# A change to a kernel

A Trainium2 kernel in Tile for eight cores. Each change is traced through the code before it is run; then its result is given, and at the end why.

## The inputs

From the reference program:

~~~python
D_MODEL = 1024
BATCH = 1
SEQ = 1024
DEPTH = 2
N_A_LAYERS = DEPTH // 2
N_B_LAYERS = DEPTH - N_A_LAYERS
A_HEADS = 16
A_HEAD_DIM = D_MODEL // A_HEADS
A_QKV_WIDTH = 3 * A_HEADS * A_HEAD_DIM
Q_BLOCK = 128
B_GROUPS = ((128, 1), (512, 4), (2048, 16))
B_N_GROUPS = len(B_GROUPS)
B_HEADS_PER_GROUP = 8
B_HEAD_DIM = 64
B_WINDOW_STEPS = 128
B_Q_WIDTH = B_N_GROUPS * B_HEADS_PER_GROUP * B_HEAD_DIM
B_OUT_WIDTH = B_HEADS_PER_GROUP * B_HEAD_DIM
B_KV_WIDTH = 2 * B_Q_WIDTH
ALIBI_TOTAL_HEADS = B_N_GROUPS * B_HEADS_PER_GROUP
D_FF = 2816
CONV_WIDTH = 3
RMS_EPS = 1e-6
kernel_name = "yoco_fox_dilated_convffn_hybrid"
_drawn_inputs = setup_float32
def setup_float32(seed: int = 0) -> dict:
    key = jax.random.key(0)
    ks = jax.random.split(key, 16)
    f32 = jnp.float32
    def nrm(k, shape, fan_in):
        return jax.random.normal(k, shape, f32) * (fan_in ** -0.5)
    def gain(k, shape):
        return 1.0 + 0.05 * jax.random.normal(k, shape, f32)
    return {
        "x": jax.random.normal(ks[0], (BATCH, SEQ, D_MODEL), f32),
        "a_w_in": nrm(ks[1], (N_A_LAYERS, D_MODEL, A_QKV_WIDTH + A_HEADS), D_MODEL),
        "a_b_f": 2.0 + 0.1 * jax.random.normal(ks[2], (N_A_LAYERS, A_HEADS), f32),
        "a_w_out": nrm(ks[3], (N_A_LAYERS, A_HEADS * A_HEAD_DIM, D_MODEL), A_HEADS * A_HEAD_DIM),
        "b_w_q": nrm(ks[4], (N_B_LAYERS, D_MODEL, B_Q_WIDTH), D_MODEL),
        "b_w_out": nrm(ks[5], (N_B_LAYERS, B_OUT_WIDTH, D_MODEL), B_OUT_WIDTH),
        "kv_norm_g": gain(ks[6], (D_MODEL,)),
        "w_kv": nrm(ks[7], (D_MODEL, B_KV_WIDTH), D_MODEL),
        "mix_norm_g": gain(ks[8], (DEPTH, D_MODEL)),
        "ffn_norm_g": gain(ks[9], (DEPTH, D_MODEL)),
        "ffn_w_up": nrm(ks[10], (DEPTH, D_MODEL, 2 * D_FF), D_MODEL),
        "ffn_conv_w": nrm(ks[11], (DEPTH, CONV_WIDTH, 2 * D_FF), CONV_WIDTH),
        "ffn_conv_b": 0.02 * jax.random.normal(ks[12], (DEPTH, 2 * D_FF), f32),
        "ffn_w_down": nrm(ks[13], (DEPTH, D_FF, D_MODEL), D_FF),
        "final_norm_g": gain(ks[14], (D_MODEL,)),
    }
def setup_float32(seed=0):
    import zlib
    import numpy as np
    out = dict(_drawn_inputs(seed))
    spreads = {}
    factors = {'kv_norm_g': 3.212, 'ffn_conv_b': 2.865}
    for name, (base, spread) in spreads.items():
        noise = np.random.default_rng([zlib.crc32(name.encode()), seed]).standard_normal(out[name].shape)
        drawn = base * np.exp(spread * noise) if base else spread * noise
        out[name] = __import__('jax').numpy.asarray(drawn.astype(out[name].dtype))
    for name, factor in factors.items():
        out[name] = (out[name] * factor).astype(out[name].dtype)
    return out
def setup_inputs():
    return {k: jnp.asarray(v).astype(jnp.bfloat16) for k, v in setup_float32(0).items()}
~~~

## The kernel

This version passes the check below. Parts that the changes do not touch are left out, as marked.

~~~python
import numpy as np
import ml_dtypes
import concourse.bass as bass
import concourse.tile as tile
from concourse import mybir
RG = [list(range(8))]
BF = mybir.dt.bfloat16
F32 = mybir.dt.float32
ACT = mybir.ActivationFunctionType
ALU = mybir.AluOpType
AX = mybir.AxisListType
NEG = -1e30
# ... lines 13 to 38 left out
def _mask_table():
# ... lines 40 to 50 left out
    for r in range(4):
        halo = j >= 4 * i + r
        cols += [halo, own1, prev1, own2, prev2]
    ok = np.concatenate(cols, axis=1)
    return np.where(ok, 0.0, NEG).astype(ml_dtypes.bfloat16)
def kernel(tc, ins, outs):
    nc = tc.nc
    out = outs[0]
    mm = nc.tensor.matmul
    V, S, G = nc.vector, nc.scalar, nc.gpsimd
    ident_d = nc.inline_tensor(np.eye(128, dtype=np.float32).astype(ml_dtypes.bfloat16), name="ident_c")
# ... lines 62 to 69 stand in the diff
    alibi_d = nc.inline_tensor(_alibi_table(), name="alibi_c")
    mask_d = nc.inline_tensor(_mask_table(), name="mask_c")
    pid = nc.partition_id(engines=[mybir.EngineType.SP, mybir.EngineType.Activation])
    from contextlib import ExitStack
    with ExitStack() as es:
        es.enter_context(tc.manual_schedule(engines={mybir.EngineType.SP, mybir.EngineType.PE, mybir.EngineType.Activation, mybir.EngineType.DVE}))
        cp = es.enter_context(tc.sbuf_pool(name="consts", bufs=1))
        wp = es.enter_context(tc.sbuf_pool(name="wts", bufs=1))
        ap_ = es.enter_context(tc.sbuf_pool(name="acts", bufs=1))
        sp = es.enter_context(tc.sbuf_pool(name="small", bufs=4))
# ... lines 80 to 90 stand in the diff
        nc.scalar.dma_start(out=gains[:, 0, :], in_=ins["mix_norm_g"][0].rearrange("(k p) -> p k", p=128))
        for t in range(1, 4):
            load_x(t)
        nc.sync.dma_start(out=w_in[:, :, 256:384], in_=wi[:, :, bass.ds(pid * 128 + 2048, 128)])
        nc.sync.dma_start(out=w_in[:, :, 384:386], in_=wi[:, :, bass.ds(pid * 2 + 3072, 2)])
        for j in range(2):
            nc.sync.dma_start(out=w_in[:, :, 128 * j:128 * j + 128], in_=wi[:, :, bass.ds(pid * 128 + 1024 * j, 128)])
        bft = cp.tile([128, 2], BF, name="bft")
# ... lines 99 to 116 stand in the diff
            cws = ins["ffn_conv_w"][l].rearrange("t (w c) -> c w t", w=2)
            cbs = ins["ffn_conv_b"][l].rearrange("(w c) -> c w", w=2)
            for ct in range(3):
                n = 128 if ct < 2 else 96
                off = pid * 352 + 128 * ct
                for w in range(2):
                    nc.sync.dma_start(out=cwb[0:n, ct, w, 0:3], in_=cws[bass.ds(off, n), w, :])
                nc.sync.dma_start(out=cwb[0:n, ct, :, 3], in_=cbs[bass.ds(off, n), :])
            wu = wp.tile([128, 8, 704], BF, name=f"w_up{l}", tag="w_up", bufs=1)
            src = ins["ffn_w_up"][l].rearrange("(k p) n -> p k n", p=128)
            for w in range(2):
# ... lines 128 to 146 stand in the diff
        lf = cp.tile([128, 8, 2], F32, name="lf")
        halo = cp.tile([128, 6, 2], BF, name="halo")
        dbl = [pp.tile([128, 1024], F32, name=f"dbl{j}") for j in range(2)]
        sgl = [pp.tile([128, 512], F32, name=f"sgl{j}") for j in range(4)]
        def pair(hd):
            return dbl[hd[1]]
        def bank(hd):
            return (dbl if hd[0] == "d" else sgl)[hd[1]][:, 0:512]
# ... lines 155 to 157 left out
        ev = {}
# ... lines 159 to 162 left out
        def add(prio, gen, at=0.0):
            g = [prio, gen, at, None, None, 0.0]
            gens.append(g)
            advance(g, None)
# ... lines 167 to 201 left out
        def run():
            while gens:
# ... lines 204 to 223 left out
                if LOG is not None:
                    LOG.append((start, c, e, g[0], g[1].__name__))
                g[2] = start + c + HOP
                g[4], g[5] = e, g[2]
                advance(g, e)
        def exch(h, dst, src, **pat):
            with tc.collective(replica_groups=RG, shared_outs=[dst], sems=1, stream=h) as cc:
# ... lines 231 to 237 stand in the diff
        for i in range(2):
            V.memset(Qa[i][64:67, :], 1.0)
# ... lines 240 to 248 stand in the diff
            yield ("pool", 0.55)
            G.tensor_tensor(rstd[:], ss[:], mhalf[:, 0:1], ALU.pow)
# ... lines 251 to 258 stand in the diff
            for k in range(8):
                nc.tensor.transpose(pt[:, 128 * k:128 * k + 128], xn[:, 128 * k:128 * k + 128], ident[:])
# ... lines 261 to 267 stand in the diff
        def g_fold(a, b, name):
            yield ("dve", 0.6)
            V.tensor_mul(w_in[:, :, a:b], w_in[:, :, a:b], gains[:, 0, :].unsqueeze(2).to_broadcast([128, 8, b - a]))
            yield ("sig", name)
        def g_vg(h):
            hs = slice(512 * h, 512 * h + 512)
            yield ("ev", "foldv")
            bk = yield ("get", "d")
            vz = pair(bk)
            for t in range(4):
                yield ("ev", ("hT0", 4 * h + t))
# ... lines 279 to 285 stand in the diff
            V.tensor_add(z[:].rearrange("p (a t) e -> p a t e", a=2), vv[:, :, :, 128:130], bft[:].unsqueeze(1).unsqueeze(1).to_broadcast([128, 2, 2, 2]))
            na = sp.tile([128, 4, 2], F32, name="na", tag=f"na{h}", bufs=1)
            V.scalar_tensor_tensor(na[:], z[:], -1.0, z[:], ALU.mult, ALU.min)
            yield ("act", 0.45)
            e = sp.tile([128, 4, 2], F32, name="e", tag=f"e{h}", bufs=1)
            S.activation(e[:], na[:], ACT.Exp)
            l1 = sp.tile([128, 4, 2], F32, name="l1", tag=f"l1{h}", bufs=1)
# ... lines 293 to 322 left out
        def g_qk(h, j):
            hs = slice(512 * h, 512 * h + 512)
            dst, sc = ((Qa, 0.125), (Ka, 1.0))[j]
            yield ("ev", f"fold{j}")
            for t in range(4):
                yield ("ev", ("hT0", 4 * h + t))
            bk = yield ("get", "any")
            p = bank(bk)
# ... lines 331 to 344 stand in the diff
            while unitsA:
                h, q, i = unitsA.pop(0)
                nk = 128 * (q + 1)
                for e in (("c", h), ("qk", h, 0), ("qk", h, 1)):
                    yield ("ev", e)
                if h == 0:
                    bk = yield ("get", "any")
# ... lines 352 to 388 left out
                for b in range(q + 1):
                    mm(o, PT[:, 128 * b:128 * b + 128], VA[:, b, 64 * i:64 * i + 64], start=(b == 0), stop=(b == q))
                yield ("put", ph)
                yield ("act", 0.2)
                osb = ap_.tile([128, 64], BF, name="osb", tag=f"osb{n}", bufs=1)
                S.activation(osb[:], o, ACT.Copy, scale=rl[:])
                yield ("pe", 0.07)
# ... lines 396 to 481 stand in the diff
            if h == 1:
                yield ("ev", ("z", l, 0, idx))
            ub = yield ("get", "ub")
            bk = yield ("get", "b")
            pw = bank(bk)[0:n, :]
# ... lines 487 to 510 stand in the diff
            yield ("dve", 0.27)
            A0 = ap_.tile([128, 512], BF, name="A0", tag=f"A0{iu}", bufs=1)
            V.tensor_scalar_mul(A0[0:n, :], u[0:n, 0:512], cw[0:n, ct, w, 0:1])
# ... lines 514 to 516 left out
            z = ap_.tile([128, 512], BF, name="zz", tag=f"z{idx}", bufs=1)
            V.tensor_add(z[0:n, :], A2[0:n, :], A1[0:n, :])
            yield ("put", uh)
            if w == 1:
# ... lines 521 to 525 left out
                th = ap_.tile([128, 512], BF, name="th", tag=f"th{it}", bufs=1)
# ... lines 527 to 532 left out
                yield ("put", ub)
                yield ("dve", 0.35)
                V.tensor_mul(th[0:n, :], th[0:n, :], z[0:n, :])
                W["th", l, h, ct] = (th, tk)
                yield ("sig", ("z", l, h, idx))
                yield ("sig", ("th", l, h, ct))
            else:
# ... lines 540 to 618 stand in the diff
            bk = yield ("get", "any")
            p = bank(bk)
# ... lines 621 to 657 stand in the diff
                h, r = unitsB.pop(0)
                for m in range(3):
                    yield ("ev", ("pB", h, m))
                QB, KB, VB, KH, masks = W["QB"], W["KB"], W["VB"], W["KH"], W["masks"]
# ... lines 662 to 738 left out
                for b, (vt, g) in enumerate(blocks):
                    mm(o, PT[:, 128 * b:128 * b + 128], VB[:, vt, 64 * g:64 * g + 64], start=(b == 0), stop=(b == nb - 1))
                yield ("put", tk)
                yield ("act", 0.2)
                osb = ap_.tile([128, 64], BF, name="osb", tag=f"osb{n}", bufs=1)
                S.activation(osb[:], o, ACT.Copy, scale=rl[:])
                yield ("pe", 0.07)
# ... lines 746 to 771 stand in the diff
            for h in range(2):
# ... lines 773 to 779 stand in the diff
            for g in range(3):
                off = pid * 64 + 512 * g
                load(wB[:, :, 64 * g:64 * g + 64], ins["b_w_q"][0].rearrange("(k p) n -> p k n", p=128)[:, :, bass.ds(off, 64)], 4)
                for e in range(2):
                    c0 = 192 + 192 * e + 64 * g
                    load(wB[:, :, c0:c0 + 64], ins["w_kv"].rearrange("(k p) n -> p k n", p=128)[:, :, bass.ds(off + 1536 * e, 64)], 4)
            yield ("sig", "wBl")
            yield ("sp", 3.0)
# ... lines 788 to 798 stand in the diff
            for g in range(3):
                nc.sync.dma_start(out=W["KB"][g][64:70, :], in_=alibi_d[bass.ds(pid, 1), g, 0:6, :].rearrange("o r n -> (o r) n"))
                nc.sync.dma_start(out=W["QB"][g][64:70, :], in_=alibi_d[bass.ds(pid, 1), g, 6:12, :].rearrange("o r n -> (o r) n"))
# ... lines 802 to 828 stand in the diff
            yield ("sig", "wB")
        W["woA"] = w_outA
        def g_cw(l, wu, cwb):
            yield ("lat", 15.0 if l == 1 else 35.0)
            yield ("dve", 0.15)
            cw = sp.tile([128, 3, 2, 4], F32, name="cw", tag="cw", bufs=2)
            V.tensor_copy(cw[:], cwb[:])
# ... lines 836 to 840 left out
        add(30, g_cw(0, *load_ffn(0)))
        def g_g32():
            yield ("dve", 0.1)
            V.tensor_copy(g32[:, 1:5, :], gains[:, 1:5, :])
        for t in range(8):
            add(2, g_norm(t), at=(2.8 + 0.8 * t if t < 4 else 7.5 + 0.8 * t))
        add(3, g_fold(256, 386, "foldv"), at=7.5)
# ... lines 848 to 853 stand in the diff
                add(5 + 10 * h, g_qk(h, j))
        for n in range(6):
            add(10, g_laneA(n))
# ... lines 857 to 863 stand in the diff
                add(24 + h + 10 * l, g_down(l, h))
            for m in (0, 2, 1):
                add(26 + h, g_projB(h, m))
            for r in range(5 if h == 0 else 4):
                add(26.5 + h, g_projV(h, r))
        add(50, g_load())
# ... lines 870 to 872 left out
~~~

## The check

Each version is built for the chip and then run in the instruction-level simulator with its race detector on. The run must end, and the outputs must be finite and agree with the reference within bounds. A version can fail by a data race, a semaphore race, a deadlock, NaN or inf, wrong values, a read of memory that it has not written, or a refusal by the build. The simulator fills memory that was never written with NaN and refuses most reads of bytes that still belong to an earlier tile. Tile gives a tile its slot at its first write; tiles of one tag take their slots in the order in which the code first writes them, while other ready work may be reordered; a deadlock over slots is found when the kernel is built. The race detector takes semaphore waits and drains, with what follows from them, as order. Queue order serves between TensorE's matmuls and transposes, except in the row-tile case below; on another engine it does not order a compute instruction's write after an earlier compute instruction's read, whatever the distance. It also counts as data races, when nothing orders them, two engines on one PSUM bank and 32-partition quadrant, reads included; two matmuls from different row tiles of one tiling mode into one bank and quadrant; and two Pool instructions in which different Q7 cores both read or both write the same 16 partitions, the cores being counted from each operand's start partition. A wait on an engine's compute instruction covers its earlier compute instructions. Most reads of SBUF or PSUM bytes last written under another tensor's name are refused, padding included.

## Change 1, to the kernel above

~~~diff
--- before.py
+++ after.py
@@ -62,8 +62,7 @@
     tri = np.tril(np.ones((128, 128), np.float32)).T
     f32c = np.concatenate(
         [-tri, -np.ones((128, 128), np.float32),
-         (np.arange(128)[:, None] % 64 == np.arange(128)[None, :] % 64).astype(np.float32) / 1024.0,
-         (np.arange(128)[:, None] % 64 == np.arange(64)[None, :]).astype(np.float32) / -1024.0], axis=1)
+         -np.eye(128, dtype=np.float32)], axis=1)
     f32c_d = nc.inline_tensor(np.ascontiguousarray(f32c), name="f32_c")
     cm_d = nc.inline_tensor(
         np.where(np.tril(np.ones((128, 128))) > 0, 0.0, NEG).astype(ml_dtypes.bfloat16), name="cmask_c")
@@ -80,11 +79,12 @@
         pp = es.enter_context(tc.psum_pool(name="psum", bufs=1))
         S.preload_act_table_set("natural_log_exp_and_others")
         ident = cp.tile([128, 128], BF, name="ident")
-        x_sb = [wp.tile([128, 1024], BF, name="x_in", tag="wd", bufs=8) for t in range(8)]
+        x_in = [ap_.tile([128, 4, 1024], BF, name="x_in", tag="gr", bufs=4) for h in range(2)]
+        x_sb = [x_in[t // 4][:, t % 4, :] for t in range(8)]
         w_in = wp.tile([128, 8, 386], BF, name="w_in", tag="wqkv")
         wi = ins["a_w_in"][0].rearrange("(k p) n -> p k n", p=128)
         def load_x(t):
-            nc.sync.dma_start(out=x_sb[t][:], in_=ins["x"][0, 128 * t:128 * t + 128, :])
+            nc.sync.dma_start(out=x_sb[t], in_=ins["x"][0, 128 * t:128 * t + 128, :])
         load_x(0)
         nc.scalar.dma_start(out=ident[:], in_=ident_d[:, :])
         gains = cp.tile([128, 5, 8], BF, name="gains")
@@ -99,18 +99,19 @@
         nc.sync.dma_start(out=bft[:], in_=ins["a_b_f"][0:1, bass.ds(pid * 2, 2)].to_broadcast([128, 2]))
         for t in range(4, 8):
             load_x(t)
-        f32t = cp.tile([128, 448], F32, name="f32t")
+        f32t = cp.tile([128, 384], F32, name="f32t")
         nc.sync.dma_start(out=f32t[:], in_=f32c_d[:, :])
-        ntri, nones, comb, nmod = f32t[:, 0:128], f32t[:, 128:256], f32t[:, 256:384], f32t[:, 384:448]
+        ntri, nones, neye = f32t[:, 0:128], f32t[:, 128:256], f32t[:, 256:384]
         cmask = cp.tile([128, 128], BF, name="cmask")
         nc.sync.dma_start(out=cmask[:], in_=cm_d[:, :])
         for j, ap in ((1, ins["ffn_norm_g"][0]), (2, ins["kv_norm_g"]), (3, ins["mix_norm_g"][1]), (4, ins["ffn_norm_g"][1])):
             nc.sync.dma_start(out=gains[:, j, :], in_=(ap if j != 2 else ins["kv_norm_g"][:]).rearrange("(k p) -> p k", p=128))
-        xr = [ap_.tile([128, 512], BF, name=f"xr{h}", tag="xr", bufs=2) for h in range(2)]
-        for h in range(2):
-            for dh in range(2):
-                nc.sync.dma_start(out=xr[h][64 * dh:64 * dh + 64, :],
-                                  in_=ins["x"][0, bass.ds(pid * 64 + 512 * h, 64), 512 * dh:512 * dh + 512])
+        xc = wp.tile([128, 8, 128], BF, name="xc")
+        nc.sync.dma_start(out=xc[:], in_=ins["x"][0].rearrange("(t p) n -> p t n", p=128)[:, :, bass.ds(pid * 128, 128)])
+        xrT = ap_.tile([128, 1024], BF, name="xrT")
+        gf16 = cp.tile([128, 1], BF, name="gf16")
+        nc.sync.dma_start(out=gf16[:], in_=ins["final_norm_g"][bass.ds(pid * 128, 128)].rearrange("(p o) -> p o", o=1))
+        gfin = cp.tile([128, 1], F32, name="gfin")
         def load_ffn(l):
             cwb = sp.tile([128, 3, 2, 4], BF, name="cwb", tag="cwb", bufs=2)
             G.memset(cwb[:], 0.0)
@@ -128,19 +129,23 @@
                 load(wu[:, :, 352 * w:352 * w + 352], src[:, :, bass.ds(pid * 352 + 2816 * w, 352)])
             return wu, cwb
         loads = []
-        def load(dst, src, depth=2):
+        marks = {}
+        def load(dst, src, depth=2, after=None):
             d = nc.sync.dma_start(out=dst, in_=src)
             if len(loads) >= depth:
                 tc.add_manual_dep(d.ins, loads[-depth].ins.name,
                                   mybir.DependencyInfo(mybir.DependencyClass.Sync, mybir.DependencyReason.DATA), reason="pace")
+            if after is not None:
+                tc.add_manual_dep(d.ins, marks[after], mybir.DependencyInfo(mybir.DependencyClass.Sync, mybir.DependencyReason.DATA), reason="late load")
             loads.append(d)
-        w_outA = wp.tile([128, 8, 1024], BF, name="w_outA", tag="wo")
-        for e in range(4):
-            load(w_outA[:, 2 * e:2 * e + 2, :], ins["a_w_out"][0, 256 * e:256 * e + 256, :].rearrange("(k p) n -> p k n", p=128))
+        w_outA = wp.tile([128, 8, 128], BF, name="w_outA")
+        load(w_outA[:], ins["a_w_out"][0].rearrange("(k p) n -> p k n", p=128)[:, :, bass.ds(pid * 128, 128)])
         epsb = cp.tile([128, 1], F32, name="epsb")
         V.memset(epsb[:], 1e-6)
         mhalf = cp.tile([128, 1], F32, name="mhalf")
         V.memset(mhalf[:], -0.5)
+        ones = cp.tile([128, 1], BF, name="ones")
+        V.memset(ones[:], 1.0)
         g32 = cp.tile([128, 5, 8], F32, name="g32")
         pre = cp.tile([128, 8, 2], F32, name="pre")
         V.memset(pre[:, 0, :], 0.0)
@@ -231,7 +236,7 @@
                 (recv,) = cc.sems
                 inc = cc.remote_dma_broadcast_einops(dst, src, remote_sem=recv, **pat)
                 cc.wait_inc(recv, inc, acquire=[dst])
-        hT0 = [[ap_.tile([128, 4, 512], BF, name="hT", tag=f"hT{j}", bufs=3) for j in range(2)] for h in range(2)]
+        hT0 = [ap_.tile([128, 8, 512], BF, name="hT", tag="hT", bufs=3) for h in range(2)]
         Qa = [ap_.tile([70, 1024], BF, name=f"Qa{i}", tag="qk", bufs=6) for i in range(2)]
         Ka = [ap_.tile([70, 1024], BF, name=f"Ka{i}", tag="qk", bufs=6) for i in range(2)]
         VA = ap_.tile([128, 8, 128], BF, name="VA", tag="vv", bufs=1)
@@ -240,9 +245,9 @@
         def g_norm(t):
             h = t // 4
             yield ("act", 1.05)
-            junk = ap_.tile([128, 1024], BF, name="junk", tag="gs", bufs=2)
+            junk = ap_.tile([128, 1024], BF, name="junk", tag="junk", bufs=2)
             ss = sp.tile([128, 1], F32, name="ss", tag=f"ss{t}", bufs=1)
-            S.activation(junk[:], x_sb[t][:], ACT.Square, scale=1.0 / 32.0, accum_out=ss[:])
+            S.activation(junk[:], x_sb[t], ACT.Square, scale=1.0 / 32.0, accum_out=ss[:])
             yield ("dve", 0.07)
             rstd = sp.tile([128, 1], F32, name="rstd", tag=f"rstd{t}", bufs=1)
             V.tensor_scalar_add(ss[:], ss[:], 1e-6)
@@ -251,8 +256,8 @@
             xh = yield ("get", "xn")
             ix = xh[1]
             yield ("dve", 0.4)
-            xn = ap_.tile([128, 1024], BF, name="xn", tag=("fa0", "fa1", "gr")[ix], bufs=(1, 1, 2)[ix])
-            V.tensor_scalar_mul(xn[:], x_sb[t][:], rstd[:])
+            xn = ap_.tile([128, 1024], BF, name="xn", tag=f"xn{ix}", bufs=1)
+            V.tensor_scalar_mul(xn[:], x_sb[t], rstd[:])
             bk = yield ("get", "any")
             yield ("pe", 0.55)
             pt = bank(bk).bitcast(BF)
@@ -261,7 +266,7 @@
             yield ("put", xh)
             for j in range(2):
                 e = yield ("any", 0.5, 0.36)
-                dst = hT0[h][j][:, :, 128 * (t % 4):128 * (t % 4) + 128]
+                dst = hT0[h][:, 4 * j:4 * j + 4, 128 * (t % 4):128 * (t % 4) + 128]
                 (S.copy if e == "act" else V.tensor_copy)(dst, pt[:, 512 * j:512 * j + 512].rearrange("p (k s) -> p k s", k=4))
             yield ("put", bk)
             yield ("sig", ("hT0", t))
@@ -279,7 +284,7 @@
                 yield ("pe", 0.56)
                 o = vz[:, 512 * (t // 2) + 130 * (t % 2):512 * (t // 2) + 130 * (t % 2) + 130]
                 for k in range(8):
-                    mm(o, hT0[h][k // 4][:, k % 4, 128 * t:128 * t + 128], w_in[:, k, 256:386], start=(k == 0), stop=(k == 7))
+                    mm(o, hT0[h][:, k, 128 * t:128 * t + 128], w_in[:, k, 256:386], start=(k == 0), stop=(k == 7))
             vv = vz[:].rearrange("p (a b) -> p a b", a=2)[:, :, 0:260].rearrange("p a (t e) -> p a t e", t=2)
             yield ("dve", 0.2)
             z = sp.tile([128, 4, 2], F32, name="z", tag=f"z{h}", bufs=1)
@@ -331,14 +336,14 @@
             for k in range(8):
                 if k % 4 == 0:
                     yield ("pe", 1.06)
-                mm(p, w_in[:, k, 128 * j:128 * j + 128], hT0[h][k // 4][:, k % 4, :], start=(k == 0), stop=(k == 7))
+                mm(p, w_in[:, k, 128 * j:128 * j + 128], hT0[h][:, k, :], start=(k == 0), stop=(k == 7))
             yield ("act", 0.5)
             S.activation(dst[0][0:64, hs], p[0:64, :], ACT.Copy, scale=sc)
             yield ("dve", 0.6)
             V.tensor_scalar_mul(dst[1][0:64, hs], p[64:128, :], sc)
             yield ("put", bk)
             yield ("sig", ("qk", h, j))
-        oT_send = [ap_.tile([128, 512], BF, name="oTs", tag="oTs", bufs=2) for h in range(2)]
+        oT_send = [[ap_.tile([128, 256], BF, name="oTs", tag=f"oTs{h}{j}", bufs=1) for j in range(2)] for h in range(2)]
         unitsA = [(h, 4 * h + q, i) for h in range(2) for q in range(4) for i in range(2)]
         left = {}
         def g_laneA(n):
@@ -396,86 +401,122 @@
                 ot = sb[64 * i:64 * i + 64, 256:384]
                 nc.tensor.transpose(ot, osb[:], ident[:])
                 yield ("dve", 0.13)
-                V.tensor_copy(oT_send[h][64 * i:64 * i + 64, 128 * (q % 4):128 * (q % 4) + 128], ot)
+                V.tensor_copy(oT_send[h][q % 4 // 2][64 * i:64 * i + 64, 128 * (q % 2):128 * (q % 2) + 128], ot)
                 yield ("put", bk)
-                left[h] = left.get(h, 8) - 1
-                if left[h] == 0:
-                    yield ("sig", ("attnA", h))
-        def g_resid(bk, r):
+                j = q % 4 // 2
+                left[h, j] = left.get((h, j), 4) - 1
+                if left[h, j] == 0:
+                    yield ("sig", ("attnA", h, j))
+        X, H, GR, W, RB, RS = {}, {}, {}, {}, {}, {}
+        def g_xr():
+            yield ("ev", ("c", 0))
+            bk = yield ("get", "b")
+            yield ("pe", 0.55)
+            pt = bank(bk).bitcast(BF)
+            for t in range(8):
+                nc.tensor.transpose(pt[:, 128 * t:128 * t + 128], xc[:, t, :], ident[:])
+            yield ("act", 0.9)
+            S.copy(xrT[:], pt)
+            yield ("put", bk)
+            yield ("dve", 0.07)
+            V.tensor_copy(gfin[:], gf16[:])
+            yield ("sig", "xrT")
+        def views(y, r, byres):
+            if byres:
+                return y.rearrange("p (r i) -> p r i", r=4), r.rearrange("p (i r) -> p r i", r=4)
+            return y, r
+        def sums(bk, sq, byres, n):
+            for t in range(n):
+                if byres and t < 4:
+                    st_ = sq.rearrange("p (i r) -> p r i", r=4)[:, t, :]
+                else:
+                    st_ = sq[:, 128 * (t if t < 4 else 3):128 * (t if t < 4 else 3) + 128]
+                mm(bank(bk)[:, t:t + 1], st_, ones[:], start=True, stop=True)
+        def rstd_of(ssa, n, h):
+            ss = sp.tile([128, 5], F32, name="ssum", tag=f"ssum{h}", bufs=2)
+            V.tensor_reduce(ss[:, 0:n], ssa[:, :, 0:n].rearrange("p r t -> p t r"), axis=AX.X, op=ALU.add)
+            return ss
+        def g_normgather(key, bk, h, res_, ybyres, byres):
+            n = 5 if byres else 4
+            y, r = views(bank(bk), res_, ybyres)
+            yield ("dve", 0.63)
+            hm = ap_.tile([128, 512], BF, name="hm", tag=f"hm{h}", bufs=1)
+            hv = views(bank(bk), hm[:], ybyres)[1]
+            V.tensor_add(hv, y, r)
+            yield ("act", 0.5)
+            sq = ap_.tile([128, 512], BF, name="sq", tag=f"sq{h}", bufs=1)
+            S.activation(sq[:], hm[:], ACT.Square)
             yield ("dve", 0.63)
             xo = ap_.tile([128, 512], F32, name="xo", tag="xo", bufs=3)
-            V.tensor_add(xo[:], bank(bk), r[:])
-            return xo
-        def g_normgather(key, xo, bk, h, natural):
-            pt = bank(bk)[:, 256:512].bitcast(BF)
-            def g_transpose():
-                yield ("ev", ("xo", key))
-                yield ("dve", 0.35)
-                xb = ap_.tile([128, 512], BF, name="xb", tag=f"xnr{h}", bufs=1)
-                V.tensor_copy(xb[:], xo[:])
-                yield ("pe", 0.28)
-                for b in range(4):
-                    nc.tensor.transpose(pt[:, 128 * b:128 * b + 128], xb[:, 128 * b:128 * b + 128], ident[:])
-                yield ("sig", ("xT", key))
-            yield ("sig", ("xo", key))
-            add(0, g_transpose())
-            yield ("act", 0.62)
-            hm = ap_.tile([128, 8, 64], BF, name="hm", tag=f"hm{h}", bufs=1)
-            ss = sp.tile([128, 1], F32, name="ss2", tag=f"ss2{h}", bufs=2)
-            S.activation(hm[:].rearrange("p k s -> p (k s)"), xo[:], ACT.Square, accum_out=ss[:])
-            yield ("dve", 0.09)
-            sd = sp.tile([128, 64], F32, name="sd", tag=f"sd{h}", bufs=1)
-            V.tensor_scalar(sd[:], nmod, ss[:], -1e-6 / 128.0, ALU.mult, ALU.add)
-            yield ("pe", 0.25)
-            ms = bank(bk)[:, 0:64]
-            mm(ms, nones, sd[:], start=True, stop=True)
-            yield ("act", 0.52)
-            rb = sp.tile([128, 64], F32, name="rb", tag=f"rb{h}", bufs=1)
-            S.activation(sd[:], ms, ACT.Ln)
-            S.activation(rb[:], sd[:], ACT.Exp, scale=-0.5)
-            yield ("ev", ("xT", key))
-            pv = pt.rearrange("p (b e s) -> p b e s", b=4, e=2)
-            for e in range(2):
-                yield ("dve", 0.33)
-                V.tensor_mul(hm[:, 4 * e:4 * e + 4, :], pv[:, :, e, :], rb[:].unsqueeze(1).to_broadcast([128, 4, 64]))
-            yield ("put", bk)
-            yield ("coll", 3.2)
-            hT = [ap_.tile([128, 4, 512] if natural else [128, 8, 4, 64], BF, name="hT", tag=f"hT{j}", bufs=3) for j in range(2)]
-            with tc.collective(replica_groups=RG, shared_outs=[hT[0][:], hT[1][:]], sems=2, stream=h) as cc:
-                incs = []
-                for j in range(2):
-                    dst = hT[j][:].rearrange("p k (R s) -> p k R s", R=8) if natural else hT[j][:]
-                    pat = "R p k s -> S p k R s" if natural else "R p k s -> S p R k s"
-                    incs.append(cc.remote_dma_broadcast_einops(dst, hm[:, 4 * j:4 * j + 4, :], remote_sem=cc.sems[j], repeat=pat))
-                for j in range(2):
-                    cc.wait_inc(cc.sems[j], incs[j], acquire=[hT[j][:]])
+            V.tensor_add(views(bank(bk), xo[:], ybyres)[1], y, r)
+            X[key] = xo[:]
+            yield ("pe", 0.3)
+            sums(bk, sq[:], byres, n)
+            yield ("dve", 0.07)
+            ssp = sp.tile([128, 5], F32, name="ssp", tag=f"ssp{h}", bufs=1)
+            V.tensor_copy(ssp[:, 0:n], bank(bk)[:, 0:n])
+            yield ("coll", 1.9)
+            hT = ap_.tile([128, 8, 512], BF, name="hT", tag="hT", bufs=3)
+            ssa = sp.tile([128, 8, 5], F32, name="ssa", tag=f"ssa{h}", bufs=1)
+            with tc.collective(replica_groups=RG, shared_outs=[hT[:], ssa[:]], sems=2, stream=h) as cc:
+                i0 = cc.remote_dma_broadcast_einops(hT[:], hm[:], remote_sem=cc.sems[0], repeat="R p s -> S p R s")
+                i1 = cc.remote_dma_broadcast_einops(ssa[:, :, 0:n], ssp[:, 0:n], remote_sem=cc.sems[1], repeat="R p s -> S p R s")
+                cc.wait_inc(cc.sems[0], i0, acquire=[hT[:]])
+                cc.wait_inc(cc.sems[1], i1, acquire=[ssa[:]])
+            H[key] = hT
+            def g_rb():
+                yield ("ev", ("hU", key))
+                yield ("lat", 0.5)
+                yield ("dve", 0.15)
+                ss = rstd_of(ssa, n, h)
+                yield ("act", 0.45)
+                S.activation(ss[:, 0:n], ss[:, 0:n], ACT.Ln, scale=1.0 / 1024.0, bias=epsb[:])
+                S.activation(ss[:, 0:n], ss[:, 0:n], ACT.Exp, scale=-0.5)
+                RS[key] = ss
+                yield ("dve", 0.62)
+                dg = ap_.tile([128, 4, 128], F32, name="dg", tag="dg", bufs=2)
+                V.tensor_mul(dg[:], neye.unsqueeze(1).to_broadcast([128, 4, 128]), ss[:, 0:4].unsqueeze(2).to_broadcast([128, 4, 128]))
+                yield ("pe", 1.0)
+                mm(bank(bk), nones, dg[:].rearrange("p t s -> p (t s)"), start=True, stop=True)
+                yield ("act", 0.5)
+                rb = ap_.tile([128, 512], F32, name="rb", tag=f"rb{h}", bufs=1)
+                S.copy(rb[:], bank(bk))
+                RB[key] = rb
+                yield ("put", bk)
+                yield ("sig", ("rb", key))
+            add(0, g_rb())
             yield ("lat", 0.4)
-            return hT
-        X, H, GR, W = {}, {}, {}, {}
+            yield ("sig", ("hU", key))
         def g_mix(st, h, src, w_out, np_, res_):
-            yield ("ev", (("attnA", "attnB")[st], h))
-            yield ("coll", 0.6)
-            oa = ap_.tile([np_, 8, 64], BF, name="oa", tag="oa", bufs=2)
-            exch(h, oa[:], src[h][:].rearrange("p (r s) -> p r s", r=8), rearrange="R p S s -> S p R s")
-            yield ("lat", 1.6)
-            if st == 1:
-                yield ("ev", "w_outB")
-            bk = yield ("get", "any")
-            y = bank(bk)
-            w = W[w_out]
-            for R in range(8):
-                if R % 4 == 0:
-                    yield ("pe", 1.06)
-                for e in range(2):
-                    mm(y[64 * e:64 * e + 64, :], oa[:, R, :], w[0:np_, R, 512 * e:512 * e + 512], start=(R == 0), stop=(R == 7))
-            X[2 * st, h] = yield from g_resid(bk, res_(h))
+            got = {}
+            def g_piece(j):
+                yield ("ev", (("attnA", "attnB")[st], h, j))
+                yield ("coll", 1.6 if st == 0 else 0.9)
+                oa = ap_.tile([np_, 8, 256], BF, name="oa", tag="oa", bufs=3)
+                exch(h, oa[:], src[h][j][:], repeat="R p s -> S p R s")
+                yield ("lat", 1.4)
+                if st == 1:
+                    yield ("ev", "w_outB")
+                else:
+                    yield ("ev", "xrT")
+                if "bk" not in got:
+                    got["bk"] = yield ("get", "any")
+                y = bank(got["bk"])
+                w = W[w_out]
+                yield ("pe", 1.3)
+                for R in range(8):
+                    mm(y[:, 256 * j:256 * j + 256], w[0:np_, R, :], oa[:, R, :], start=(R == 0), stop=(R == 7))
+                yield ("sig", ("mixp", st, h, j))
+            for j in range(2):
+                add(0, g_piece(j))
+            for j in range(2):
+                yield ("ev", ("mixp", st, h, j))
             yield ("sig", ("mixed", st, h))
-            H[2 * st, h] = yield from g_normgather((st, h), X[2 * st, h], bk, h, False)
-            yield ("sig", ("hU", st, h))
-        def g_up(l, h, ct, w, gs):
+            yield from g_normgather((2 * st, h), got["bk"], h, res_(h), st == 1, False)
+        def g_up(l, h, ct, w):
             n = 128 if ct < 2 else 96
             idx = ct * 2 + w
-            yield ("ev", ("hU", l, h))
+            yield ("ev", ("hU", (2 * l, h)))
             yield ("ev", ("w_up", l))
             hT = H[2 * l, h]
             wu, cw = W["w_up", l]
@@ -487,24 +528,26 @@
             for k in range(8):
                 if k % 4 == 0:
                     yield ("pe", 1.06)
-                mm(pw, wu[:, k, 352 * w + 128 * ct:352 * w + 128 * ct + n], hT[k // 4][:, :, k % 4, :], start=(k == 0), stop=(k == 7))
+                mm(pw, wu[:, k, 352 * w + 128 * ct:352 * w + 128 * ct + n], hT[:, k, :], start=(k == 0), stop=(k == 7))
+            yield ("ev", ("rb", (2 * l, h)))
+            rb = RB[2 * l, h]
             uh = yield ("get", "u")
             iu = uh[1]
-            yield ("act", 0.5)
+            yield ("dve", 0.6)
             u = ap_.tile([128, 514], BF, name="u", tag=f"u{iu}", bufs=1)
             if h == 0:
                 G.memset(u[0:n, 0:2], 0.0)
             else:
                 G.tensor_copy(u[0:n, 0:2], halo[0:n, idx, :])
-            S.activation(u[0:n, 2:514], pw, ACT.Copy)
-            if h == 0:
-                G.tensor_copy(halo[0:n, idx, :], u[0:n, 512:514])
-            yield ("act", 0.68)
-            A2 = ap_.tile([128, 512], BF, name="A2", tag=f"A2{iu}", bufs=1)
-            S.activation(A2[0:n, :], pw, ACT.Identity, scale=cw[0:n, ct, w, 2:3], bias=cw[0:n, ct, w, 3:4])
+            V.tensor_mul(u[0:n, 2:514], pw, rb[0:n, :])
             if w == 0:
                 yield ("put", bk)
                 yield ("put", ub)
+            if h == 0:
+                G.tensor_copy(halo[0:n, idx, :], u[0:n, 512:514])
+            yield ("act", 0.5)
+            A2 = ap_.tile([128, 512], BF, name="A2", tag=f"A2{iu}", bufs=1)
+            S.activation(A2[0:n, :], u[0:n, 2:514], ACT.Identity, scale=cw[0:n, ct, w, 2:3], bias=cw[0:n, ct, w, 3:4])
             yield ("dve", 0.27)
             A1 = ap_.tile([128, 512], BF, name="A1", tag=f"A1{iu}", bufs=1)
             V.tensor_scalar_mul(A1[0:n, :], u[0:n, 1:513], cw[0:n, ct, w, 1:2])
@@ -540,79 +583,97 @@
                 yield ("ev", ("th", l, h, ct))
                 th, tk = W["th", l, h, ct]
                 yield ("dve", 0.35)
-                V.tensor_mul(gs[0:n, :, ct, :], th[0:n, :].rearrange("p (r s) -> p r s", r=8), z[0:n, :].rearrange("p (r s) -> p r s", r=8))
+                gs = ap_.tile([128, 512], BF, name="gs", tag="gs", bufs=4)
+                V.tensor_mul(gs[0:n, :], th[0:n, :], z[0:n, :])
+                W["gs", l, h, ct] = gs
                 yield ("put", tk)
                 yield ("sig", ("z", l, h, idx))
                 yield ("sig", ("g", l, h, ct))
         def g_ffn(l, h, prio):
-            yield ("ev", ("hU", l, h))
-            gs = ap_.tile([128, 8, 3, 64], BF, name="gs", tag="gs", bufs=2)
-            G.memset(gs[96:128, :, 2, :], 0.0)
+            yield ("ev", ("hU", (2 * l, h)))
             for j, (ct, w) in enumerate(((0, 1), (0, 0), (1, 1), (2, 1), (1, 0), (2, 0))):
-                add(prio + 0.05 * j, g_up(l, h, ct, w, gs))
+                add(prio + 0.05 * j, g_up(l, h, ct, w))
             for ct in range(3):
+                n = 128 if ct < 2 else 96
                 yield ("ev", ("g", l, h, ct))
-            yield ("coll", 1.5)
-            gr = ap_.tile([128, 8, 3, 64], BF, name="gr", tag="gr", bufs=2)
-            exch(h, gr[:], gs[:], rearrange="R p S c s -> S p R c s")
-            GR[l, h] = gr
-            yield ("lat", 1.6)
-            yield ("sig", ("gr", l, h))
+                yield ("coll", 2.9 if ct < 2 else 2.2)
+                gr = ap_.tile([128, 8, 512], BF, name="gr", tag="gr", bufs=4)
+                exch(h, gr[0:n], W["gs", l, h, ct][0:n, :], repeat="R p s -> S p R s")
+                GR[l, h, ct] = gr
+                yield ("lat", 1.5)
+                yield ("sig", ("gr", l, h, ct))
         def g_down(l, h):
-            yield ("ev", ("gr", l, h))
+            yield ("ev", ("gr", l, h, 0))
             yield ("ev", ("wd", l))
-            gr, wd = GR[l, h], W["wd", l]
+            wd = W["wd", l]
             bk = yield ("get", "any")
             y = bank(bk)
-            for R in range(8):
-                yield ("pe", 0.8)
-                for ct in range(3):
-                    n = 128 if ct < 2 else 96
-                    for e in range(2):
-                        mm(y[64 * e:64 * e + 64, :], gr[0:n, R, ct, :], wd[R][0:n, ct, 512 * e:512 * e + 512],
-                           start=(R == 0 and ct == 0), stop=(R == 7 and ct == 2))
+            for ct in range(3):
+                yield ("ev", ("gr", l, h, ct))
+                gr = GR[l, h, ct]
+                n = 128 if ct < 2 else 96
+                for R in range(8):
+                    if R % 4 == 0:
+                        yield ("pe", 1.06)
+                    mm(y, wd[0:n, R, ct, :], gr[0:n, R, :], start=(R == 0 and ct == 0), stop=(R == 7 and ct == 2))
             yield ("sig", ("down", l, h))
             add(0, g_after_down(l, h, bk))
         def g_after_down(l, h, bk):
             yield ("ev", ("down", l, h))
-            xo = yield from g_resid(bk, X[2 * l, h])
-            X[2 * l + 1, h] = xo
             if l == 0:
-                H[1, h] = yield from g_normgather(("B", h), xo, bk, h, True)
-                yield ("sig", ("hB", h))
+                yield from g_normgather((1, h), bk, h, X[0, h], False, True)
                 return
-            yield ("act", 0.62)
-            fo = ap_.tile([128, 512], BF, name="fo", tag=f"xnr{h}", bufs=1)
-            ss = sp.tile([128, 1], F32, name="ss2", tag=f"ss2{h}", bufs=2)
-            S.activation(fo[:], xo[:], ACT.Square, accum_out=ss[:])
-            yield ("pe", 0.25)
-            tp = bank(bk)[:, 0:1]
-            mm(tp, comb, ss[:], start=True, stop=True)
-            yield ("act", 0.45)
-            rstd = sp.tile([128, 1], F32, name="rstd2", tag=f"rstd2{h}", bufs=2)
-            S.activation(ss[:], tp, ACT.Ln, bias=epsb[:])
-            S.activation(rstd[:], ss[:], ACT.Exp, scale=-0.5)
+            yield ("dve", 0.63)
+            xo = ap_.tile([128, 512], F32, name="xo", tag="xo", bufs=3)
+            V.tensor_add(xo[:], bank(bk), X[2, h])
+            yield ("act", 0.5)
+            sq = ap_.tile([128, 512], BF, name="sq", tag=f"sq{h}", bufs=1)
+            S.activation(sq[:], xo[:], ACT.Square)
+            yield ("dve", 0.35)
+            xg = ap_.tile([128, 512], BF, name="hm", tag=f"hm{h}", bufs=1)
+            V.tensor_scalar_mul(xg[:], xo[:], gfin[:])
+            yield ("pe", 0.55)
+            pt = bank(bk)[:, 256:512].bitcast(BF)
+            for t in range(4):
+                nc.tensor.transpose(pt[:, 128 * t:128 * t + 128], xg[:, 128 * t:128 * t + 128], ident[:])
+            sums(bk, sq[:], False, 4)
+            fo = ap_.tile([128, 512], BF, name="fo", tag="fo", bufs=2)
+            yield ("dve", 0.35)
+            V.tensor_copy(fo[:], pt)
+            yield ("dve", 0.07)
+            ssp = sp.tile([128, 5], F32, name="ssp", tag=f"ssp{h}", bufs=1)
+            V.tensor_copy(ssp[:, 0:4], bank(bk)[:, 0:4])
             yield ("put", bk)
-            for j in range(2):
-                yield ("dve", 0.36)
-                c = slice(256 * j, 256 * j + 256)
-                V.scalar_tensor_tensor(fo[:, c], xo[:, c], rstd[:], W["gfin"][:, c], ALU.mult, ALU.mult)
-            fa = [ap_.tile([128, 8, 256], BF, name="fa", tag=f"fa{j}", bufs=1) for j in range(2)]
             yield ("coll", 3.2)
-            with tc.collective(replica_groups=RG, shared_outs=[fa[0][:], fa[1][:]], sems=2, stream=h) as cc:
-                incs = [cc.remote_dma_broadcast_einops(fa[j][:], fo[:, 256 * j:256 * j + 256], remote_sem=cc.sems[j], repeat="R p n -> S p R n") for j in range(2)]
+            fa = [ap_.tile([128, 8, 2, 128], BF, name="fa", tag="gr", bufs=4) for j in range(2)]
+            ssa = sp.tile([128, 8, 5], F32, name="ssa", tag=f"ssa{h}", bufs=1)
+            with tc.collective(replica_groups=RG, shared_outs=[ssa[:], fa[0][:], fa[1][:]], sems=3, stream=h) as cc:
+                incs = [cc.remote_dma_broadcast_einops(ssa[:, :, 0:4], ssp[:, 0:4], remote_sem=cc.sems[2], repeat="R p s -> S p R s")]
+                incs = [cc.remote_dma_broadcast_einops(fa[j][:], fo[:, 256 * j:256 * j + 256].rearrange("p (t c) -> p t c", t=2), remote_sem=cc.sems[j], repeat="R p t c -> S p R t c") for j in range(2)] + incs
+                cc.wait_inc(cc.sems[2], incs[2], acquire=[ssa[:]])
                 for j in range(2):
                     cc.wait_inc(cc.sems[j], incs[j], acquire=[fa[j][:]])
-            for j in range(2):
-                yield ("sp", 1.0)
-                for e in range(2):
-                    (nc.scalar if e == 1 and h == 1 else nc.sync).dma_start(
-                        out=out[0, 512 * h:512 * h + 512, 512 * e + 256 * j:512 * e + 256 * j + 256].rearrange("(R j) n -> j R n", R=8),
-                        in_=fa[j][64 * e:64 * e + 64, :, :])
+            yield ("dve", 0.15)
+            ss = rstd_of(ssa, 4, h)
+            yield ("act", 0.45)
+            S.activation(ss[:, 0:4], ss[:, 0:4], ACT.Ln, scale=1.0 / 1024.0, bias=epsb[:])
+            S.activation(ss[:, 0:4], ss[:, 0:4], ACT.Exp, scale=-0.5)
+            ob = ap_.tile([128, 4, 1024], BF, name="ob", tag="hT", bufs=3)
+            for t in range(4):
+                e = yield ("any", 0.95, 0.6)
+                src = fa[t // 2][:, :, t % 2, :]
+                dst = ob[:, t, :].rearrange("p (R c) -> p R c", R=8)
+                if e == "act":
+                    S.activation(dst, src, ACT.Copy, scale=ss[:, t:t + 1])
+                else:
+                    V.tensor_scalar_mul(dst, src, ss[:, t:t + 1])
+                yield ("sp", 0.5)
+                r0 = 512 * h + 128 * t
+                (nc.scalar if t % 2 == 1 and h == 1 else nc.sync).dma_start(out=out[0, r0:r0 + 128, :], in_=ob[:, t, :])
         def g_projB(h, m):
-            yield ("ev", ("hB", h))
+            yield ("ev", ("hU", (1, h)))
             yield ("ev", "wB")
-            hp = [t[:].rearrange("p k (i r) -> p k r i", r=4) for t in H[1, h]]
+            hp = H[1, h][:].rearrange("p k (i r) -> p k r i", r=4)
             hs = slice(512 * h, 512 * h + 512)
             QB, KB, wB = W["QB"], W["KB"], W["wB"]
             dst = [QB[0], QB[1], QB[2], KB[0], KB[1], KB[2]]
@@ -621,37 +682,40 @@
             for k in range(8):
                 if k % 4 == 0:
                     yield ("pe", 1.06)
-                mm(p, wB[:, k, 128 * m:128 * m + 128], hp[k // 4][:, k % 4, :, :], start=(k == 0), stop=(k == 7))
-            yield ("act", 0.5)
-            S.activation(dst[2 * m][0:64, hs], p[0:64, :], ACT.Copy, scale=0.125 if m < 2 else 1.0)
-            e = yield ("any", 0.5, 0.6)
-            sc = 0.125 if m == 0 else 1.0
-            if e == "act":
-                S.activation(dst[2 * m + 1][0:64, hs], p[64:128, :], ACT.Copy, scale=sc)
-            else:
-                V.tensor_scalar_mul(dst[2 * m + 1][0:64, hs], p[64:128, :], sc)
+                mm(p, wB[:, k, 128 * m:128 * m + 128], hp[:, k, :, :], start=(k == 0), stop=(k == 7))
+            yield ("ev", ("rb", (1, h)))
+            rb = RB[1, h]
+            for e in range(2):
+                yield ("dve", 0.6)
+                V.tensor_mul(dst[2 * m + e][0:64, hs], p[64 * e:64 * e + 64, :], rb[64 * e:64 * e + 64, :])
             yield ("put", bk)
             yield ("sig", ("pB", h, m))
         def g_projV(h, r):
-            yield ("ev", ("hB", h))
+            yield ("ev", ("hU", (1, h)))
             yield ("ev", "wB")
             hT, wB, VB = H[1, h], W["wB"], W["VB"]
-            hp = [t[:].rearrange("p k (i r) -> p k r i", r=4) for t in hT]
+            hp = hT[:].rearrange("p k (i r) -> p k r i", r=4)
             bk = yield ("get", "any")
             yield ("pe", 0.8 if r < 4 else 0.3)
             p = bank(bk)
             n = 192 if r < 4 else 64
             for k in range(8):
-                mm(p[:, 0:n], hp[k // 4][:, k % 4, r, :] if r < 4 else hT[k // 4][:, k % 4, 384:512], wB[:, k, 384:384 + n], start=(k == 0), stop=(k == 7))
-            e = yield ("any", 0.23, 0.26)
-            (S.copy if e == "act" else V.tensor_copy)(VB[:, 4 * h + r if r < 4 else 8, 0:n], p[:, 0:n])
+                mm(p[:, 0:n], hp[:, k, r, :] if r < 4 else hT[:, k, 384:512], wB[:, k, 384:384 + n], start=(k == 0), stop=(k == 7))
+            yield ("ev", ("rb", (1, h)))
+            sc = RS[1, h][:, r:r + 1]
+            vo = VB[:, 4 * h + r if r < 4 else 8, 0:n]
+            e = yield ("any", 0.27, 0.26)
+            if e == "act":
+                S.activation(vo, p[:, 0:n], ACT.Copy, scale=sc)
+            else:
+                V.tensor_scalar_mul(vo, p[:, 0:n], sc)
             yield ("put", bk)
             if r == 4:
                 yield ("ev", ("pB", 0, 1))
                 yield ("dve", 0.2)
                 V.tensor_copy(W["KH"][:].rearrange("p (i r) -> p r i", r=4), W["KB"][0][0:70, 0:512].rearrange("p (r i) -> p r i", r=4)[:, :, 96:128])
             yield ("sig", ("pV", h, r))
-        oB_send = [ap_.tile([64, 512], BF, name="oBs", tag="oBs", bufs=2) for h in range(2)]
+        oB_send = [[ap_.tile([64, 256], BF, name="oBs", tag=f"oBs{h}{j}", bufs=1) for j in range(2)] for h in range(2)]
         unitsB = [(h, r) for h in range(2) for r in range(4)]
         def g_laneB(n):
             while unitsB:
@@ -746,26 +810,23 @@
                 ot = sb[0:64, 256:384]
                 nc.tensor.transpose(ot, osb[:], ident[:])
                 yield ("dve", 0.13)
-                V.tensor_copy(oB_send[h][:].rearrange("p (i r) -> p r i", r=4)[:, r, :], ot)
+                V.tensor_copy(oB_send[h][r // 2][:, 128 * (r % 2):128 * (r % 2) + 128], ot)
                 yield ("put", bk)
-                left["B", h] = left.get(("B", h), 4) - 1
-                if left["B", h] == 0:
-                    yield ("sig", ("attnB", h))
+                j = r // 2
+                left["B", h, j] = left.get(("B", h, j), 2) - 1
+                if left["B", h, j] == 0:
+                    yield ("sig", ("attnB", h, j))
         def g_load():
             yield ("ev", ("hT0", 7))
-            wd = []
             for l in range(2):
                 if l == 1:
-                    yield ("ev", ("hB", 1))
                     yield ("ev", "w_up1 issued")
-                    wd = []
-                for R in range(8):
-                    yield ("sp", 2.2)
-                    c = wp.tile([128, 3, 1024], BF, name="wd", tag="wd", bufs=8)
-                    r0 = 352 * R
-                    load(c[:, 0:2, :], ins["ffn_w_down"][l, r0:r0 + 256, :].rearrange("(t p) n -> p t n", p=128))
-                    load(c[0:96, 2, :], ins["ffn_w_down"][l, r0 + 256:r0 + 352, :])
-                    wd.append(c)
+                yield ("sp", 5.0)
+                wd = wp.tile([128, 8, 3, 128], BF, name="wd", tag="wd", bufs=2)
+                src = ins["ffn_w_down"][l].rearrange("(R c) n -> c R n", R=8)
+                for ct in range(3):
+                    n = 128 if ct < 2 else 96
+                    load(wd[0:n, :, ct, :], src[128 * ct:128 * ct + n, :, bass.ds(pid * 128, 128)])
                 W["wd", l] = wd
                 yield ("sig", ("wd", l))
         def g_loadB():
@@ -773,7 +834,7 @@
                 yield ("ev", ("c", h))
                 yield ("ev", ("qk", h, 0))
                 yield ("ev", ("qk", h, 1))
-            yield ("ev", ("hU", 0, 1))
+            yield ("ev", ("wd", 0))
             yield ("sp", 8.0)
             wB = wp.tile([128, 8, 576], BF, name="wB", tag="wqkv")
             W["wB"] = wB
@@ -788,11 +849,9 @@
             masks = cp.tile([128, 29, 128], BF, name="masks")
             W["masks"] = masks
             load(masks[:], mask_d[:, :].rearrange("p (b n) -> p b n", b=29))
-            W["gfin"] = cp.tile([128, 512], BF, name="gfin")
-            for e in range(2):
-                nc.sync.dma_start(out=W["gfin"][64 * e:64 * e + 64, :], in_=ins["final_norm_g"][512 * e:512 * e + 512].unsqueeze(0).to_broadcast([64, 512]))
-            yield ("ev", ("attnA", 0))
-            yield ("ev", ("attnA", 1))
+            for h in range(2):
+                for j in range(2):
+                    yield ("ev", ("attnA", h, j))
             yield ("sp", 2.0)
             W["QB"] = [ap_.tile([70, 1024], BF, name=f"QB{g}", tag="qk", bufs=6) for g in range(3)]
             W["KB"] = [ap_.tile([70, 1024], BF, name=f"KB{g}", tag="qk", bufs=6) for g in range(3)]
@@ -802,27 +861,24 @@
             W["VB"] = ap_.tile([128, 9, 192], BF, name="VB", tag="vv", bufs=1)
             W["KH"] = ap_.tile([70, 128], BF, name="KH", tag="KH", bufs=1)
             yield ("sig", "wBl2")
-            yield ("ev", ("mixed", 0, 1))
-            yield ("sp", 3.5)
-            wo = wp.tile([128, 8, 1024], BF, name="w_outB", tag="wo")
+            yield ("sp", 1.0)
+            wo = wp.tile([64, 8, 128], BF, name="w_outB")
             W["woB"] = wo
-            for e in range(2):
-                load(wo[0:64, 4 * e:4 * e + 4, :], ins["b_w_out"][0, 256 * e:256 * e + 256, :].rearrange("(r p) n -> p r n", p=64))
+            load(wo[:], ins["b_w_out"][0].rearrange("(r p) n -> p r n", p=64)[:, :, bass.ds(pid * 128, 128)])
             yield ("sig", "w_outB")
             for ct in range(3):
                 yield ("ev", ("g", 0, 1, ct))
-            yield ("ev", ("hB", 0))
             yield ("sp", 5.5)
             wu1 = load_ffn(1)
             yield ("sig", "w_up1 issued")
             yield from g_cw(1, *wu1)
         def g_foldB():
             yield ("ev", "wBl")
-            yield ("lat", 2.0)
+            yield ("lat", 4.0)
             wB = W["wB"]
             for k in range(8):
                 yield ("dve", 0.12)
-                V.tensor_scalar_mul(wB[:, k, 0:192], wB[:, k, 0:192], g32[:, 3, k:k + 1])
+                V.tensor_scalar(wB[:, k, 0:192], wB[:, k, 0:192], g32[:, 3, k:k + 1], 0.125, ALU.mult, ALU.mult)
                 yield ("dve", 0.17)
                 V.tensor_scalar_mul(wB[:, k, 192:576], wB[:, k, 192:576], g32[:, 2, k:k + 1])
             yield ("ev", "wBl2")
@@ -848,6 +904,7 @@
         add(3, g_fold(0, 128, "fold0"), at=9.0)
         add(3, g_fold(128, 256, "fold1"), at=10.5)
         add(9, g_g32(), at=25.0)
+        add(8, g_xr())
         for h in range(2):
             add(4 + 10 * h, g_vg(h))
             for j in range(2):
@@ -857,7 +914,7 @@
         for n in range(4):
             add(10, g_laneB(n))
         for h in range(2):
-            add(0, g_mix(0, h, oT_send, "woA", 128, lambda h: xr[h]))
+            add(0, g_mix(0, h, oT_send, "woA", 128, lambda h: xrT[:, 512 * h:512 * h + 512]))
             add(0, g_mix(1, h, oB_send, "woB", 64, lambda h: X[1, h]))
             for l in range(2):
                 add(20 + h + 10 * l, g_ffn(l, h, 20 + h + 10 * l))
~~~

### Trace

1. Hunks in order.
- Constants: `f32c` loses `comb`/`nmod`, gains `-eye`; `f32t` is [128,384].
- `x_sb`: slices of two `x_in` [128,4,1024] tiles in tag "gr" (4 slots).
- `xc`, `xrT`, `gf16`, `gfin` replace `xr` and the broadcast `gfin`.
- `load` gains an unused `after`; `w_outA` becomes a 128-column slice; `ones` is new.
- `hT0`: one [128,8,512] tile per half, tag "hT", 3 slots; `junk`, `xn` get own tags.
- `oT_send`/`oB_send`: two 256-column pieces per half.
- `g_resid` and the old norm give way to `g_xr`, `views`, `sums`, `rstd_of`, `g_rb`: activations are channel-major and rstd is applied after the projection.
- `g_mix` pieces; `g_up` scales by `rb`; `gs`/`gr` per `ct`; new `g_down` and output; `projB`/`projV` scaled; loads and waits reordered.

2. Constants. The widths are 128+128+128 = 384, matching `f32t`. In `mm(bank(bk), nones, dg...)`, `dg[p,t,s] = -δ(p,s)·ss[p,t]`, and the weights are -1, so out[m,128t+s] = ss[s,t]. The signs cancel. The output is 512 fp32, one whole bank, within the one-bank limit the Trainium skill states.

3. `sums`: stationary `sq` [128 channels,128 tokens], moving `ones` [128,1], output column t. Does it destroy y? y is read by `V.tensor_add(hv, y, r)` and by the `xo` add, both earlier in code, so the tracked order puts PE after them. Each column is a complete group with `start=True`. By the skill's PSUM page the start flag clears bits, not data, so columns 0..t-1 survive. `ssp` reads only 0:n, which are exactly the columns written.

4. Token order. For key (1,h), `byres` holds: t=0..3 take tokens i·4+t, and t=4 takes columns 384:512. `rb` from `ss[:,0:4]` is therefore in residue order, matching projB's `hp[:, k, :, :]` = (r,i). projV r uses `RS[...][:, r]`, and r=4 pairs with `hT[:, k, 384:512]`. For key (2,h), y is in residue order because `oB_send[h][r//2]` places r at 128(r%2) inside piece r//2, so column 128r+i. `views` writes y(r,i) into `hm` "(i r)", giving natural order; sums and `rb` are natural, as the convolution needs. Keys (0,h) and (3,h) are natural throughout.

5. Residual. `xc[:, t, :]` is [128 tokens,128 channels]; eight transposes fill 1024 bf16 columns, one 2 KiB bank, copied to `xrT`. The first use is guarded by `("ev","xrT")` in `g_piece`, and `mixp` follows for both pieces.

6. `g_mix` matmuls: the `w` slice [128,128] for rank R is rows 128R.., matching send partitions 64i+d; `oa` is [128,8,256]. Pieces j=0 and j=1 share a bank and each start clears its bits. Can they interleave? One `yield ("pe", 1.3)` precedes all eight matmuls, so the groups are contiguous. Another question is `if "bk" not in got: got["bk"] = yield ("get", "any")`: if piece 0 is still waiting when piece 1 tests, two banks are taken and half of y is lost. Piece 0 has priority 0 and its collective is earlier, and six banks exist; the allocator lines are left out. This remains a possibility only.

7. "gr" slots: x_in 0 and 1 take two and are last read by norms 3 and 7; gr(0,0,0) and (0,0,1) take the others, and (0,0,2) reuses x_in. Six gr for l=0 against four slots: the fifth needs a release by down(0,0), whose matmuls consume already delivered tiles in `ct` order and need no later gr. The wait is acyclic. `fa` (4 KiB) fits the 8 KiB slot; gr(1,1,*) plus two `fa` needs five at worst, released by down(1,1). `gs` with four slots is freed by its exchange.

8. "hT": two hT0, then one live per half, with H[1,0] perhaps still live beside H[2,0]. hT0[h] is finished before attention h ends; H[0,h] is read by all ups before `g` signals; H[1,h] is read by projections that signal before attention B of that half ends, except projV(0,4), for which only the units of half 1 wait. `ob` follows H[2,h]. Three slots suffice. "xo" holds one per half plus the new one: three.

9. Partial rows. For ct=2, `gr[0:96]` is written and `gr[0:n, R, :]` with n=96 is read; `wd[0:n, :, ct, :]` matches. `ssa[:, :, 0:n]` alone is reduced. The removed `G.memset(gs...)` padding has no reader left.

10. `g_up`: `V.tensor_mul(u, pw, rb)` has one PSUM input, which is legal. `A2` now reads `u` after that. The bank is released early only for w==0; the w==1 release lies in lines left out. In projB, `p[64:128]` and `rb[64:128]` come from different memories and write partitions 0:64, a shift the earlier `tensor_scalar_mul` also made. The 0.125 moves into `wB` columns 0:192, exactly QB0..2.

11. Held banks: `g_up` and projB wait for `("rb", ...)` while holding a bank, but `g_rb` reuses the bank its norm holds, needing no new one. It waits for `("hU", key)`, signalled by the norm itself. No printed waiter on the old `("hB",h)` or `("attnA",h)` remains.

12. Output. `bank[:,256:512]` as bf16 is 512 columns of transposes; sums use columns 0:4. `incs` ends as [fa0, fa1, ssa], and the waits use sems 0, 1, 2 to match. `src = fa[t//2][:, :, t%2, :]` gives channel 128R+c; rows are 512h+128t+p; `gfin` is per channel before the transpose. Correct.

13. Space: wd falls from 48 to 12 KiB, wo from 16 to 4, while gr grows to 32 KiB and `oa`, `rb`, `dg`, `xn` add about 20. No overflow is indicated.

14. No certain fault is found. The riskiest new access is the overwriting of y's bank by `sums` and the `rb` matmul, closed by the preceding `V.tensor_add(views(bank(bk), xo[:], ybyres)[1], y, r)`. The `got` test is the residual risk. The forecast is a pass.

Verdict before the run: it passes the check (chance of passing: 76 in 100).

### Result

The version passed the check.

## Why change 1 passed

A near version read memory that it had not written, or went out of bounds:

~~~text
concourse.bass_interp.WorkerFailure: Worker process crashed during simulation: 3 (exit code 1), 4 (exit code 1)
Worker 3 raised RuntimeError: Attempt to read data for sbuf tensor ssp_908 (id: 180) accessed memory that's partially uninitialized
(The other workers' errors are in this exception's `raised`, and on stderr.)
~~~

From that version to this one:

~~~diff
--- before.py
+++ after.py
@@ -461,5 +461,5 @@
             with tc.collective(replica_groups=RG, shared_outs=[hT[:], ssa[:]], sems=2, stream=h) as cc:
                 i0 = cc.remote_dma_broadcast_einops(hT[:], hm[:], remote_sem=cc.sems[0], repeat="R p s -> S p R s")
-                i1 = cc.remote_dma_broadcast_einops(ssa[:, :, 0:5], ssp[:, 0:5], remote_sem=cc.sems[1], repeat="R p s -> S p R s")
+                i1 = cc.remote_dma_broadcast_einops(ssa[:, :, 0:n], ssp[:, 0:n], remote_sem=cc.sems[1], repeat="R p s -> S p R s")
                 cc.wait_inc(cc.sems[0], i0, acquire=[hT[:]])
                 cc.wait_inc(cc.sems[1], i1, acquire=[ssa[:]])
@@ -649,5 +649,5 @@
             ssa = sp.tile([128, 8, 5], F32, name="ssa", tag=f"ssa{h}", bufs=1)
             with tc.collective(replica_groups=RG, shared_outs=[ssa[:], fa[0][:], fa[1][:]], sems=3, stream=h) as cc:
-                incs = [cc.remote_dma_broadcast_einops(ssa[:, :, 0:5], ssp[:, 0:5], remote_sem=cc.sems[2], repeat="R p s -> S p R s")]
+                incs = [cc.remote_dma_broadcast_einops(ssa[:, :, 0:4], ssp[:, 0:4], remote_sem=cc.sems[2], repeat="R p s -> S p R s")]
                 incs = [cc.remote_dma_broadcast_einops(fa[j][:], fo[:, 256 * j:256 * j + 256].rearrange("p (t c) -> p t c", t=2), remote_sem=cc.sems[j], repeat="R p t c -> S p R t c") for j in range(2)] + incs
                 cc.wait_inc(cc.sems[2], incs[2], acquire=[ssa[:]])
~~~

The place that broke in the near version is the sum exchange. `ssp` and `ssa` are allocated five columns wide, but only `g_after_down` at `l == 0` passes `byres` True, so only there `n` is 5. The first call, `g_mix(0, ...)`, and `g_mix(1, ...)` have `n` = 4, and `V.tensor_copy(ssp[:, 0:n], bank(bk)[:, 0:n])` leaves column 4 unwritten. The final norm writes `ssp[:, 0:4]` only.

This version sends exactly what was written: `ssp[:, 0:n]` in `g_normgather`, `ssp[:, 0:4]` in the final norm. The near version sent `0:5` in both. Its message names `ssp_908` as "partially uninitialized", which fits four written columns of five. The message does not say which send; likely it is `g_normgather` with key (0, h), the first one reached. The rule comes from the check: memory never written may as a rule not be read, and a send reads its source.

On the receiving side `rstd_of` reduces only `ssa[:, :, 0:n]`, and `acquire=[ssa[:]]` makes that read wait for the count. An unwritten fifth column would therefore have been sent but never reduced when `n` is 4; its effect on a chip was not run.

The trace in hindsight. The forecast was right. Step 3 came nearest, with "`ssp` reads only 0:n, which are exactly the columns written", and step 9 added that only `ssa[:, :, 0:n]` is reduced. Neither quoted the send of `ssp`, where the near version failed. Step 4 names a key (3,h) that does not exist: the final norm runs in `g_after_down` and stores under no key, though its order is natural, as the step says. Step 6 is false in "six banks exist": two `dbl` tiles of two banks and four `sgl` tiles make eight, of which `bank()` can return six. Its doubt about `got` rested on the left-out allocator; the pass settles it for the simulated schedule. Step 13 formed no total, and its "about 20" is low: three `oa` of 4 KiB, two `rb` and two `dg` of 2 KiB each and the `xn` tiles come to 24 KiB or more before the old tiles are taken off; the build settles space. Step 14 named the `sums` overwrite as the riskiest access, not the width of the send.

To carry over. When a buffer is allocated at its largest width but filled to a width that depends on the caller, check that every send from it uses the filled width for each caller, not only the reduction at the receiver.
